# A change to a kernel

A Trainium2 kernel in raw Bass. Each change is traced through the code before it is run; then its result is given, and at the end why.

## The inputs

From the reference program:

~~~python
D_MODEL = 1024
BATCH = 1
SEQ = 256
DEPTH = 2
CHUNK = 64
N_META = 16
Q_BLOCK = 128
EPS = 1e-6
ROPE_THETA = 10000.0
RET_HEADS = 4
RET_QK_DIM = 128
RET_V_DIM = 128
RET_QK_W = RET_HEADS * RET_QK_DIM
RET_WIDTH = RET_HEADS * RET_V_DIM
MLA_HEADS = 4
MLA_NOPE = 128
MLA_ROPE = 64
MLA_V = 128
MLA_Q_RANK = 256
MLA_KV_RANK = 128
MLA_WIDTH = MLA_HEADS * MLA_V
MIX_WIDTH = RET_WIDTH + MLA_WIDTH
IN_SIZES = (RET_QK_W, RET_QK_W, RET_WIDTH, RET_WIDTH, MLA_Q_RANK, MLA_KV_RANK, MLA_ROPE)
D_IN = sum(IN_SIZES)
IN_SPLITS = tuple(int(s) for s in np.cumsum(IN_SIZES)[:-1])
D_FF = 3584
N_EXPERTS = 8
TOP_K = 2
N_DENSE = (DEPTH + 1) // 2
N_MOE = DEPTH // 2
kernel_name = "hybrid_retention_mla_moe_chunk_causal"
_drawn_inputs = setup_inputs
def setup_inputs(seed: int = 0) -> dict:
    key = jax.random.key(seed)
    ks = jax.random.split(key, 24)
    f32 = jnp.float32
    def nrm(k, shape, fan_in):
        return jax.random.normal(k, shape, f32) * (fan_in ** -0.5)
    def gain(k, shape):
        return 1.0 + 0.02 * jax.random.normal(k, shape, f32)
    return {
        "x": jax.random.normal(ks[0], (BATCH, SEQ, D_MODEL), f32),
        "meta_tokens": jax.random.normal(ks[1], (N_META, D_MODEL), f32),
        "attn_norm": gain(ks[2], (DEPTH, D_MODEL)),
        "w_in": nrm(ks[3], (DEPTH, D_MODEL, D_IN), D_MODEL),
        "q_norm": gain(ks[4], (DEPTH, MLA_Q_RANK)),
        "w_uq": nrm(ks[5], (DEPTH, MLA_Q_RANK, MLA_HEADS * (MLA_NOPE + MLA_ROPE)), MLA_Q_RANK),
        "kv_norm": gain(ks[6], (DEPTH, MLA_KV_RANK)),
        "w_ukv": nrm(ks[7], (DEPTH, MLA_KV_RANK, MLA_HEADS * (MLA_NOPE + MLA_V)), MLA_KV_RANK),
        "ret_out_gain": gain(ks[8], (DEPTH, RET_WIDTH)),
        "mla_out_gain": gain(ks[9], (DEPTH, MLA_WIDTH)),
        "w_out": nrm(ks[10], (DEPTH, MIX_WIDTH, D_MODEL), MIX_WIDTH),
        "ffn_norm": gain(ks[11], (DEPTH, D_MODEL)),
        "dense_w_gate": nrm(ks[12], (N_DENSE, D_MODEL, D_FF), D_MODEL),
        "dense_w_up": nrm(ks[13], (N_DENSE, D_MODEL, D_FF), D_MODEL),
        "dense_w_down": nrm(ks[14], (N_DENSE, D_FF, D_MODEL), D_FF),
        "router_w": nrm(ks[15], (N_MOE, D_MODEL, N_EXPERTS), D_MODEL),
        "moe_w_gate": nrm(ks[16], (N_MOE, N_EXPERTS, D_MODEL, D_FF), D_MODEL),
        "moe_w_up": nrm(ks[17], (N_MOE, N_EXPERTS, D_MODEL, D_FF), D_MODEL),
        "moe_w_down": nrm(ks[18], (N_MOE, N_EXPERTS, D_FF, D_MODEL), D_FF),
        "final_norm": gain(ks[19], (D_MODEL,)),
    }
def setup_inputs(seed=0):
    import zlib
    import numpy as np
    out = dict(_drawn_inputs(seed))
    spreads = {}
    factors = {'ret_out_gain': 4.641, 'final_norm': 8.163, 'q_norm': 3.572, 'ffn_norm': 3.396}
    for name, (base, spread) in spreads.items():
        noise = np.random.default_rng([zlib.crc32(name.encode()), seed]).standard_normal(out[name].shape)
        drawn = base * np.exp(spread * noise) if base else spread * noise
        out[name] = __import__('jax').numpy.asarray(drawn.astype(out[name].dtype))
    for name, factor in factors.items():
        out[name] = (out[name] * factor).astype(out[name].dtype)
    return out
~~~

## The kernel

This version passes the check below. Parts that the changes do not touch are left out, as marked.

~~~python
from contextlib import ExitStack
import numpy as np
import concourse.bass as bass
from concourse import mybir
F32 = mybir.dt.float32
F32R = mybir.dt.float32r
I32 = mybir.dt.int32
ALU = mybir.AluOpType
ACT = mybir.ActivationFunctionType
AX = mybir.AxisListType
P = 128
D = 1024
DK = D // P
META = 16
FRAMES = 256
# ... lines 16 to 18 left out
HEADS = 4
QR, KVR = 256, 128
ROPE = 64
SCALE = (P + ROPE) ** -0.5
DFF = 3584
EXPERTS = 8
# ... lines 25 to 30 stand in the diff
UNIT = 2048
SLOTS = 6
HSLOTS = 3
MOE_SLOTS = SLOTS + 2 * HSLOTS
UQ_COLS, UKV_COLS = 1536, 1024
DECAY, MASK = 384, 416
T1_COLS, T2_COLS = HEADS * DECAY + MASK, L
ATTN_UNITS = 18
CHUNKS = DFF // 256
FFN_UNITS = 3 * CHUNKS
DENSE_AT = ATTN_UNITS
ATTN1_AT = ATTN_UNITS + FFN_UNITS
MOE_AT = 2 * ATTN_UNITS + FFN_UNITS
FF_GROUPS = 4
FQ = DFF // (4 * FF_GROUPS)
FF_TILES = 4 * FQ // P
EXPERT_UNITS = FF_GROUPS * (DK + (FF_TILES + 1) // 2)
N_UNITS = MOE_AT + EXPERTS * EXPERT_UNITS
ROUNDS = -(-FRAMES // CAP)
PASSES = ROUNDS * EXPERTS
SLOT_COLS = PASSES + 1
# ... lines 52 to 56 left out
C_ID = 4 * L
C_TRI, C_IOTA = C_ID + P, C_ID + 2 * P
C_LOW = C_IOTA + P
C_ROW = C_LOW + EXPERTS * EXPERTS
# ... lines 61 to 86 left out
FFN_POS = {key: n for n, key in enumerate(FFN_ORDER)}
MOE_ORDER = moe_order()
MOE_POS = {key: m for m, key in enumerate(MOE_ORDER)}
def moe_cols(key):
    return 8 * FQ if key[0] == "w" else D * min(2, FF_TILES - 2 * key[2])
def is_direct(n):
    return (n - (ATTN1_AT if n >= ATTN1_AT else 0)) in DIRECT
PIECES = [(0, slice(j * 512, (j + 1) * 512), j, j == 3) for j in range(4)]
PIECES += [(1, slice(j * 1024, (j + 1) * 1024), 3, j == 1) for j in range(2)]
SPLIT_OF = {}
DIRECT_OF = {}
for _n in range(MOE_AT):
    _t = DIRECT_OF if is_direct(_n) else SPLIT_OF
    _t[_n] = len(_t)
MOE_SPLIT = len(SPLIT_OF)
UNIT_OF = {v: k for k, v in SPLIT_OF.items()}
def build(nc, stream, h0, gains, router_w, fnorm, consts, out):
    with ExitStack() as ctx:
        def sb(name, shape, dt=F32):
            return ctx.enter_context(nc.sbuf_tensor(name, shape, dt))
        def sem(name):
            return ctx.enter_context(nc.semaphore(name))
        ring_at = -(-nc.sbuf_base // 32) * 32
        ring = sb("ring", [P, SLOTS, UNIT])
        w_hi = sb("w_hi", [P, HSLOTS, UNIT], F32R)
        w_lo = sb("w_lo", [P, HSLOTS, UNIT], F32R)
        moe_ring = nc.alloc_sbuf_tensor_at("moe_ring", [P, MOE_SLOTS, UNIT], F32, offset=ring_at)
        hT = sb("hT", [P, DK, L])
        sq = sb("sq", [P, 8 * L])
        sq3 = sq[:, :].rearrange("p (k t) -> p k t", k=8)
        scratch = sb("scratch", [P, SCRATCH])
        parts = sb("parts", [P, 24 * L], F32R)
# ... lines 119 to 124 left out
        g_sb = sb("g_sb", [P, G_COLS])
        c_sb = sb("c_sb", [P, C_COLS])
        rw_sb = sb("rw_sb", [P, DK, EXPERTS])
        rw_gain = sb("rw_gain", [P, DK, EXPERTS])
        ones = sb("ones", [P, P])[:, :]
        warm = sb("warm", [P, 1])
        eps_sb = sb("eps_sb", [P, 1])
        nmx = sb("nmx", [P, HEADS, 3])
        sums = sb("sums", [P, HEADS, 3])
        rounds_sb = sb("rounds_sb", [P, 2], I32)
        r_row = sb("r_row", [P, L])
        cos_r, sin_r = sb("cos_r", [P, L]), sb("sin_r", [P, L])
        slot_sb = sb("slot_sb", [P, TILES_OF, SLOT_COLS, 3], I32)
        slot_gate = sb("slot_gate", [P, SLOT_COLS, TILES_OF])
        slot_norm = sb("slot_norm", [P, SLOT_COLS, TILES_OF])
# ... lines 140 to 145 stand in the diff
        hn_rows = nc.dram_tensor("hn_rows", (FRAMES, D), F32).ap()
        acc_rows = nc.dram_tensor("acc_rows", (FRAMES + CAP, D), F32).ap()
        slot_rows = nc.dram_tensor("slot_rows", (CAP * SLOT_COLS, 3), I32).ap()
        at = [0]
        def carve(n):
            a = scratch[:, at[0]:at[0] + n]
            at[0] += n
            assert at[0] <= SCRATCH, at[0]
            return a
        def carve3(a, b):
            return carve(a * b).rearrange("p (a b) -> p a b", a=a)
# ... lines 157 to 159 left out
        qpe, kpe, ckv, cq = carve3(2, L), carve(L), carve(L), carve3(2, L)
        raw = carve3(3, L)
        turned = rg[:, 0:3, :]
        rot = carve(L)
# ... lines 164 to 171 left out
        G = carve3(2, CAP)
        graded = carve(512)
        route = carve3(EXPERTS, 2)
        far = carve3(2, EXPERTS)
        logit, sel, gate = carve3(2, EXPERTS), carve3(2, EXPERTS), carve3(2, EXPERTS)
        cmp_a, cmp_b = carve3(2 * EXPERTS, EXPERTS), carve3(2 * EXPERTS, EXPERTS)
# ... lines 178 to 184 stand in the diff
        h_flat = hT[:, :, :].rearrange("p k t -> p (k t)")
        xt = h_flat[:, 0:TILES_OF * DK * TOK].rearrange("p (s c) -> p s c", s=TILES_OF)
        a_moe = h_flat[:, TILES_OF * DK * TOK:TILES_OF * (DK * TOK + FQ)].rearrange("p (s c) -> p s c", s=TILES_OF)
        ht = carve(FF_GROUPS * TILES_OF * FQ).rearrange("p (b s c) -> p b s c", b=FF_GROUPS, s=TILES_OF)
        assert at[0] <= GAIN_AT
        gain_row = scratch[:, GAIN_AT:GAIN_AT + D]
# ... lines 191 to 195 left out
        place = scratch[:, GAIN_AT + 2 * D:GAIN_AT + 2 * D + 2 * EXPERTS].rearrange("p (t e) -> p t e", t=2)
# ... lines 197 to 200 left out
        banks = ctx.enter_context(nc.psum_tensor("bank", [P, 8, 512], F32))
        bank = [banks[:, i, :] for i in range(8)]
        slot_in = [sem(f"slot_in{i}") for i in range(MOE_SLOTS)]
        direct_used, split_hi, split_lo, w_used = sem("direct_used"), sem("split_hi"), sem("split_lo"), sem("w_used")
# ... lines 205 to 220 left out
        sc_done, sc_free, p1_ready, exp_done, p2_ready = (
            sem("sc_done"), sem("sc_free"), sem("p1_ready"), sem("exp_done"), sem("p2_ready"))
        pt_done, pt_free, rs_done, decayed = sem("pt_done"), sem("pt_free"), sem("rs_done"), sem("decayed")
        silu_g, mix_ready, wo_done = sem("silu_g"), sem("mix_ready"), sem("wo_done")
        gu_done, silu_done, a_ready, d_done = sem("gu_done"), sem("silu_done"), sem("a_ready"), sem("d_done")
        link_sem = sem("vector_link")
# ... lines 227 to 233 stand in the diff
        g_ready, gt_done, xg_ready = sem("g_ready"), sem("gt_done"), sem("xg_ready")
        table_set, table_out, table_link, pair_set, slot_out, table_in = (
            sem("table_set"), sem("table_out"), sem("table_link"), sem("pair_set"), sem("slot_out"), sem("table_in"))
        ranked, gates_in = sem("ranked"), sem("gates_in")
        gates_ready, hn_out, rows_in, rows_set = sem("gates_ready"), sem("hn_out"), sem("rows_in"), sem("rows_set")
        acc_out, acc_in = sem("acc_out"), sem("acc_in")
# ... lines 240 to 244 left out
        def col(c, n=P):
            return c_sb[:, c:c + n]
        ident, tri = col(C_ID), col(C_TRI)
        def gain(c):
            return g_sb[:, c:c + 1]
        def slot(unit):
            return ring[:, unit % SLOTS, :]
        def moe_place(m):
            s = m % MOE_SLOTS
            if s < SLOTS:
                return s
            n = MOE_SPLIT - HSLOTS + (s - SLOTS) // 2
            return SLOTS + n % HSLOTS + HSLOTS * (s % 2)
        def moe_unit(m):
            return moe_ring[:, moe_place(m), 0:moe_cols(MOE_ORDER[m])]
        def moe_arrivals(m):
            return 16 * ((MOE_AT // SLOTS if m % MOE_SLOTS < SLOTS else 0) + m // MOE_SLOTS + 1)
        def arrived(eng, unit):
            eng.wait_ge(slot_in[unit % SLOTS], 16 * (unit // SLOTS + 1))
        def split(eng, unit):
            n = SPLIT_OF[unit]
            eng.wait_ge(split_lo, n + 1)
            return w_hi[:, n % HSLOTS, :], w_lo[:, n % HSLOTS, :]
# ... lines 268 to 285 left out
        def _(sp):
            def load(n, cols=UNIT):
                if n >= SLOTS:
                    old = n - SLOTS
                    if is_direct(old):
                        sp.wait_ge(direct_used, DIRECT_OF[old] + 1)
                    else:
                        sp.wait_ge(split_lo, SPLIT_OF[old] + 1)
                sp.dma_start(ring[:, n % SLOTS, 0:cols], stream[n, :, 0:cols]).then_inc(slot_in[n % SLOTS], 16)
            for u, c, i, end in PIECES:
                sp.dma_start(ring[:, u, c], stream[u, :, c]).then_inc(slot_in[u] if end else first_in[i], 16)
            load(2)
            load(3)
            sp.dma_start(c_sb[:, :], consts).then_inc(const_in, 16)
            sp.dma_start(rw_sb[:, :, :], router_w).then_inc(rw_in, 16)
            for n in range(4, MOE_AT):
                b = n - ATTN1_AT if n >= ATTN1_AT else n
                load(n, used_cols.get(b, UNIT) if b < ATTN_UNITS else UNIT)
# ... lines 304 to 330 stand in the diff
            sp.dma_start(out[0:P, :], res[:, 0, :]).then_inc(out_stored, 16)
            sp.wait_ge(res_ready, 2)
            sp.dma_start(out[P:2 * P, 0:512], res[:, 1, 0:512]).then_inc(out_stored, 16)
            sp.wait_ge(out_stored, 48)
        @block.gpsimd
        def _(pool):
# ... lines 337 to 343 left out
            g = g_sb[:, G_FFN + DK:G_FFN + 2 * DK].unsqueeze(2).to_broadcast([P, DK, EXPERTS])
            nc.gpsimd.tensor_tensor(rw_gain[:, :, :], rw_sb[:, :, :], g, ALU.mult).then_inc(rw_ready, 1)
            nc.gpsimd.iota(slot_sb[:, 0, :, 0:1], [[0, SLOT_COLS]], base=FRAMES, channel_multiplier=1).then_inc(table_set, 1)
# ... lines 347 to 351 left out
            pool.dma_start(slot_rows.rearrange("(c n) w -> c n w", c=CAP), slot_sb[0:CAP, 0, :, :]).then_inc(table_out, 16)
            pool.wait_ge(const_in, 16)
            pool.dma_start(acc_rows[FRAMES:FRAMES + CAP, :], c_sb[0:CAP, 0:D]).then_inc(acc_out, 16)
# ... lines 355 to 359 left out
            def step(ins):
                table_step[0] += 1
                ins.then_inc(table_link, 1)
                pool.wait_ge(table_link, table_step[0])
            def pick(dst, tmp, hot, values):
                step(nc.gpsimd.tensor_tensor(tmp, hot, values, ALU.mult))
                step(nc.gpsimd.tensor_tensor(tmp[:, :, 0:4], tmp[:, :, 0:4], tmp[:, :, 4:8], ALU.add))
                step(nc.gpsimd.tensor_tensor(tmp[:, :, 0:2], tmp[:, :, 0:2], tmp[:, :, 2:4], ALU.add))
                step(nc.gpsimd.tensor_tensor(dst, tmp[:, :, 0:1], tmp[:, :, 1:2], ALU.add))
            pool.wait_ge(ranked, 1)
            pick(v12[:, :, 0:1], gate, oh1, logit)
            pick(v12[:, :, 1:2], gate, oh2, logit)
            step(nc.gpsimd.tensor_tensor(v12[:, :, 2:3], v12[:, :, 1:2], v12[:, :, 0:1], ALU.subtract))
# ... lines 373 to 379 stand in the diff
            step(nc.gpsimd.tensor_scalar(slot_up2, slot_f, float(2 * CAP * SLOT_COLS), float(EXPERTS - CAP * SLOT_COLS), ALU.is_ge, ALU.mult))
            step(nc.gpsimd.tensor_tensor(slot_up, slot_f, slot_up, ALU.add))
            step(nc.gpsimd.tensor_tensor(slot_up, slot_up, slot_up2, ALU.add))
            step(nc.gpsimd.tensor_copy(tok_slot[:, :].rearrange("p (t i) -> p t i", t=2), slot_up))
            pair_gate = tok_pair[:, :, 1:2].bitcast(F32).rearrange("p (t i) n -> p t i n", t=2)
# ... lines 385 to 392 left out
            for n in range(4):
                pool.indirect_dma_start(
                    out=slot_rows, out_offset=bass.IndirectOffsetOnAxis(ap=tok_slot[:, n:n + 1], axis=0),
                    in_=tok_pair[:, n, :], in_offset=None).then_inc(slot_out, 16)
            pool.wait_ge(slot_out, 64)
            for q in range(4):
                pool.dma_start(slot_sb[TOK * q:TOK * (q + 1), :, :, :],
                               slot_rows.rearrange("(s t n) w -> t s n w", s=TILES_OF, t=TOK)).then_inc(table_in, 16)
            pool.wait_ge(table_in, 64)
            step(nc.gpsimd.tensor_copy(row_f[:, :, :].unsqueeze(3), slot_sb[:, :, :, 0:1]))
            step(nc.gpsimd.tensor_scalar(row_f[:, :, :], row_f[:, :, :], 4.0, col(C_QUARTER, 1), ALU.mult, ALU.add))
            step(nc.gpsimd.tensor_copy(row_of[:, :, :], row_f[:, :, :]))
            by_pass = slot_sb[:, :, :, :].rearrange("p s n w -> p n s w")
            nc.gpsimd.tensor_copy(slot_norm[:, 1:SLOT_COLS, :].unsqueeze(3), by_pass[:, 1:SLOT_COLS, :, 2:3].bitcast(F32)).then_inc(gates_ready, 1)
            nc.gpsimd.tensor_copy(slot_gate[:, :, :].unsqueeze(3), by_pass[:, :, :, 1:2].bitcast(F32)).then_inc(gates_ready, 1)
            step(nc.gpsimd.tensor_copy(slot_tok[:, :, 0, :].unsqueeze(3), by_pass[:, :, :, 0:1]))
            nc.gpsimd.tensor_scalar(slot_tok[:, :, 1, :], slot_tok[:, :, 0, :], float(P), None, ALU.subtract).then_inc(gates_ready, 1)
# ... lines 410 to 421 left out
            def rows_of(n):
                for s in range(TILES_OF):
                    pool.indirect_dma_start(
                        out=x_rows[:, s, :], out_offset=None, in_=hn_quarters,
                        in_offset=bass.IndirectOffsetOnAxis(ap=row_of[:, s, n:n + 1], axis=0),
                        bounds_check=4 * FRAMES - 1, oob_is_err=False).then_inc(rows_in, 16)
            def add_rows(n):
                for s in range(TILES_OF):
                    pool.wait_ge(ye_ready, TILES_OF * n + s + 1)
                    pool.indirect_dma_start(
                        out=acc_quarters, out_offset=bass.IndirectOffsetOnAxis(ap=row_of[:, s, n:n + 1], axis=0),
                        in_=ye[:, s, :], in_offset=None, compute_op=ALU.add).then_inc(acc_out, 16)
            def passes(first):
                for n in range(first, first + EXPERTS):
# ... lines 436 to 440 left out
            def take_back(count):
                pool.wait_ge(acc_out, 32 + 16 * TILES_OF * (count - 1))
                pool.dma_start(acc[:, :, :], acc_rows[0:FRAMES, :].rearrange("(t p) d -> p t d", t=2)).then_inc(acc_in, 16)
            passes(0)
            pool.wait_ge(rounds_ready, 1)
            rounds = pool.value_load(rounds_sb[0:1, 0:1], min_val=1, max_val=ROUNDS)
            with pool.If(rounds > 1):
                for r in range(1, ROUNDS):
                    passes(r * EXPERTS)
                take_back(PASSES)
            with pool.Else():
                take_back(EXPERTS)
# ... lines 453 to 466 stand in the diff
            def mm3(dst, sta, mov, start, stop, inc=None):
                mm(dst, sta[0], mov[0], start, False)
                mm(dst, sta[1], mov[0], False, False)
                mm(dst, sta[0], mov[1], False, stop, inc)
            def keep_clock(count, b=6):
                for _ in range(count):
                    mm(bank[b][:, 0:P], ones, ones, True, True)
            def square_sum(n):
                pe.wait_ge(sq_summed, n + 1)
                mm(norm_bank(n)[:, 0:L], ones, sq3[:, 3, :], True, True, ms_done)
            def attention(layer):
# ... lines 478 to 484 left out
                def proj(name, unit, half):
# ... lines 486 to 497 left out
                    if half:
                        used_up.append((w_used, 1))
                def proj_first(names):
# ... lines 501 to 505 left out
                    for k in range(DK):
                        if layer == 0 and k == DK - 2:
                            split(pe, u0)
                        elif layer == 0 and k % 2 == 0:
# ... lines 510 to 514 left out
                    used_up.append((w_used, 1))
                def ones_sum(name, srcs):
                    dst = rot_bank(name)
                    for i, x in enumerate(srcs):
                        mm(dst, ones, x, i == 0, i == len(srcs) - 1, out_done if i == len(srcs) - 1 else None)
                def up_q(name):
# ... lines 521 to 526 left out
                    for k in range(2):
                        mm(dst, w[:, k, tile * P:(tile + 1) * P], cq[:, k, f0:L], k == 0, k == 1, out_done if k else None)
# ... lines 529 to 661 left out
                def wo(d, heads, last):
                    w = [x.rearrange("p (k c) -> p k c", k=DK)[:, :, (d % 2) * P:(d % 2 + 1) * P]
                         for x in split(pe, u0 + U_WO + d // 2)]
                    for k in heads:
# ... lines 666 to 670 left out
                        inc = wo_done if last and k == 3 else mla_read if (d, k) == (DK - 1, DK - 1) else None
# ... lines 672 to 703 left out
            def logits(k0, k1):
# ... lines 705 to 707 left out
                for k in range(k0, k1):
                    pe.wait_ge(h_added, added + k + 1)
                    for t in range(2):
                        p0 = TILES[t][0]
                        mm(bank[6 + t][:, 0:EXPERTS], hT[:, k, p0:p0 + P], rw_gain[:, k, :],
# ... lines 713 to 720 left out
            def dense():
                def gate_up(c):
                    for j, kind in enumerate("gu"):
                        w = [x.rearrange("p (k c) -> p k c", k=DK) for x in split(pe, DENSE_AT + FFN_POS[kind, c])]
                        first = c == 0 and j == 0
# ... lines 726 to 729 left out
                        for k0, k1 in GROUPS if first else [(0, DK)]:
                            if first:
                                pe.wait_ge(row_ready, DK + k1)
                            for f in range(2):
                                for k in range(k0, k1):
                                    last = f == 1 and k == DK - 1
                                    mm3(bank[2 * j + f][:, 0:L], [x[:, k, f * P:(f + 1) * P] for x in w],
                                        row(1, k), k == 0, k == DK - 1, (gu_done if j else g_done) if last else None)
                        used_up.append((w_used, 1))
                        if first:
                            square_sum(1)
                def down(c):
# ... lines 742 to 751 left out
                    used_up.append((w_used, 1))
# ... lines 753 to 757 left out
            def routing():
# ... lines 759 to 761 left out
                mm(b[:, 0:8], tri, sel[:, 0, :], True, True)
                mm(b[:, 8:16], ones, sel[:, 0, :], True, False)
                mm(b[:, 8:16], tri, sel[:, 1, :], False, True, pos_done)
                mm(bank[3][:, 0:8], ones, sel[:, 0, :], True, False)
                mm(bank[3][:, 0:8], ones, sel[:, 1, :], False, True, total_done)
            def gather_first():
                pe.wait_ge(g_ready, 1)
                for half in range(2):
                    pe.wait_ge(gained_ready, 2 * half + 2)
                    for i in range(4):
                        for t in range(2):
                            d = 4 * half + i
# ... lines 774 to 790 stand in the diff
                                inc = None
                                if q == 3 and s == TILES_OF - 1:
                                    inc = w_used
# ... lines 794 to 819 stand in the diff
                        pe.wait_ge(ht_ready, it * (FF_GROUPS * TILES_OF) + TILES_OF * g + s + 1)
                        if s == TILES_OF - 1:
                            scatter_last(0)
                        for f in range(FF_TILES):
                            w = arrival(("d", g, f // 2)).rearrange("p (f n) -> p f n", n=D)
                            down_tile(g, f, s, w, y_tile if f == FF_TILES - 1 else None)
# ... lines 826 to 831 left out
                if last:
# ... lines 833 to 836 left out
            def scatter_last(s):
                pe.wait_ge(tokens_set, 1)
                pe.wait_ge(y_copied, s + 1)
                for half in range(2):
                    for t in range(2):
                        for q in (2 * half, 2 * half + 1):
                            r = slice(TOK * q, TOK * (q + 1))
# ... lines 844 to 848 left out
            pe.wait_ge(ones_set, 4)
            keep_clock(16)
            attention(0)
            dense()
            attention(1)
            keep_clock(5, 3)
# ... lines 855 to 864 stand in the diff
        @block.scalar
        def _(act):
            A = nc.scalar.activation
            def high(n):
                arrived(act, UNIT_OF[n])
                if n >= HSLOTS:
                    act.wait_ge(w_used, n - HSLOTS + 1)
                A(w_hi[:, n % HSLOTS, :], slot(UNIT_OF[n]), ACT.Copy).then_inc(split_hi, 1)
            def high_piece(piece):
                u, c, i, end = piece
                act.wait_ge(slot_in[u] if end else first_in[i], 16)
                A(w_hi[:, u, c], ring[:, u, c], ACT.Copy).then_inc(split_hi if end else first_hi, 1)
            def row_high(n, k):
                if n:
                    act.wait_ge(h_added, [0, 0, 8 + DK * (CHUNKS - 1)][n] + k + 1)
                elif k % 2 == 0:
# ... lines 881 to 889 left out
            def rows(n, late=(), mid=()):
                for k in range(DK):
# ... lines 892 to 899 left out
                    elif k == 6:
# ... lines 901 to 904 left out
            def attention(layer):
# ... lines 906 to 910 left out
                b = SPLIT_OF[base_of(layer)]
# ... lines 912 to 1054 left out
            def take_first(half):
                act.wait_ge(gt_done, half + 1)
                A(xt[:, :, half * P:(half + 1) * P].rearrange("p s (b t) -> p s b t", b=4),
                  bank[7 - half][:, 0:4 * CAP].rearrange("p (b s t) -> p s b t", b=4, s=TILES_OF), ACT.Copy).then_inc(xg_ready, 1 + half)
            def expert(it, final=False):
                A(norm_now[:, :], slot_norm[:, it, :], ACT.Copy).then_inc(norm_set, 1)
                act.wait_ge(norm_set, it + 1)
                for g in range(FF_GROUPS):
                    for s in range(TILES_OF):
                        if s < TILES_OF - 1:
                            act.wait_ge(e_gu, it * (FF_GROUPS * 2) + 2 * g + s + 1)
                        else:
                            act.wait_ge(w_used, it * EXPERT_UNITS + (MOE_SPLIT + MOE_POS["w", g, DK - 1] + 1))
                        if g:
                            act.wait_ge(e_af, it * (FF_GROUPS * TILES_OF) + TILES_OF * (g - 1) + s + 1)
                        A(sil_moe[:, s, :], bank[UP_BANKS[g][s]][:, 0:FQ], ACT.Silu, scale=norm_now[:, s:s + 1]).then_inc(e_silu, 1)
                if final:
                    return
                act.wait_ge(gates_ready, 3)
                act.wait_ge(acc_out, it * (16 * TILES_OF) + 32)
                for s in range(TILES_OF):
                    if s < TILES_OF - 1:
                        act.wait_ge(y_done, it * 2 + s + 1)
                    else:
                        act.wait_ge(w_used, it * EXPERT_UNITS + (MOE_SPLIT + EXPERT_UNITS))
                    A(ye[:, s, :], bank[DOWN_BANKS[s]][:, 0:256], ACT.Copy, scale=slot_gate[:, it, s:s + 1]).then_inc(ye_ready, 1)
                A(warm[:, :], eps_sb[:, :], ACT.Copy).then_inc(y_free, 1)
# ... lines 1082 to 1112 left out
            act.wait_ge(rounds_ready, 1)
            act.wait_ge(table_set, 5)
            last = act.value_load(rounds_sb[0:1, 1:2], min_val=EXPERTS - 1, max_val=PASSES - 1)
# ... lines 1116 to 1141 left out
        def _(dve):
            V = nc.vector
            chain = [0]
            def link(ins, inc=None):
                if inc is not None:
                    ins.then_inc(inc, 1)
                    dve.wait_ge(inc, 1)
                    return
                chain[0] += 1
                ins.then_inc(link_sem, 1)
                dve.wait_ge(link_sem, chain[0])
            def low(n):
                dve.wait_ge(split_hi, n + 1)
                V.tensor_tensor(w_lo[:, n % HSLOTS, :], slot(UNIT_OF[n]), w_hi[:, n % HSLOTS, :].bitcast(F32),
                                ALU.subtract).then_inc(split_lo, 1)
            def low_piece(piece):
                u, c, i, end = piece
                dve.wait_ge(split_hi if end else first_hi, (u if end else i) + 1)
                V.tensor_tensor(w_lo[:, u, c], ring[:, u, c], w_hi[:, u, c].bitcast(F32),
                                ALU.subtract).then_inc(split_lo if end else first_lo, 1)
            def row_low(n, k):
                dve.wait_ge(row_hi, n * DK + k + 1)
                high_part, low_part = row(n, k)
                V.scalar_tensor_tensor(out=low_part, in0=hT[:, k, :], scalar=row_gain(n, k), in1=high_part.bitcast(F32),
                                       op0=ALU.mult, op1=ALU.subtract).then_inc(row_ready, 1)
            def half_squares(n):
                dve.wait_ge(sq_ready, n * DK + 4)
                V.tensor_tensor(sq3[:, 2:4, :], sq3[:, 0:2, :], sq3[:, 2:4, :], ALU.add).then_inc(half_summed, 1)
            def sum_squares(n):
# ... lines 1171 to 1174 left out
                V.tensor_tensor(sq3[:, 3, :], sq3[:, 2, :], sq3[:, 3, :], ALU.add).then_inc(sq_summed, 1)
# ... lines 1176 to 1178 left out
            def attention(layer):
# ... lines 1180 to 1182 left out
                def rope(r):
# ... lines 1184 to 1204 left out
                    else:
                        V.tensor_tensor(dst, dst, rot[:, c], ALU.add).then_inc(rope_done, 1)
# ... lines 1207 to 1239 left out
                def rest_latent(half):
# ... lines 1241 to 1243 left out
                    V.tensor_tensor(dst, qn[:, x, f0:L], high_part.bitcast(F32), ALU.subtract).then_inc(mix_ready, 1)
                def rest(h):
                    dve.wait_ge(mix_hi, 6 * layer + h + 3)
                    high_part, dst = [x[:, h, f0:L] for x in ret_parts[layer]]
                    V.tensor_tensor(dst, qT[:, h, f0:L], high_part.bitcast(F32), ALU.subtract).then_inc(mix_ready, 1)
# ... lines 1249 to 1259 left out
                V.tensor_tensor(std[:, 0:2, :], std[:, 0:2, :], std[:, 2:3, :].to_broadcast([P, 2, L]), ALU.add).then_inc(mean_ready, 1)
# ... lines 1261 to 1322 left out
                for d in range(DK):
# ... lines 1324 to 1327 left out
                    V.tensor_tensor(hT[:, d, p0:L], hT[:, d, p0:L], bank[(d + 4) % 8][:, p0:L], ALU.add).then_inc(h_added, 1)
# ... lines 1329 to 1349 left out
            def dense():
                def add(c, ds):
                    for d in ds:
# ... lines 1353 to 1355 left out
                        V.tensor_tensor(hT[:, d, :], hT[:, d, :], bank[4 + d % 4][:, 0:L], ALU.add).then_inc(h_added, 1)
                for m, (kind, c) in enumerate(FFN_ORDER):
                    n = SPLIT_OF[DENSE_AT] + m + HSLOTS
# ... lines 1359 to 1362 left out
                    if kind == "u":
                        dve.wait_ge(silu_done, c + 1)
                        link(V.tensor_tensor(sil_dense, sil_dense, r_row[:, :].unsqueeze(1).to_broadcast([P, 2, L]), ALU.mult))
# ... lines 1366 to 1370 left out
                        if c:
                            add(c - 1, range(4))
                        dve.wait_ge(a_hi_ready, c + 1)
                        V.tensor_tensor(ad_lo[c % 2], a_dense, ad_hi[c % 2].bitcast(F32), ALU.subtract).then_inc(a_ready, 1)
                        if c:
                            add(c - 1, range(4, 8))
                    if m < FFN_UNITS - 2:
                        low(n)
                for d in range(DK):
                    add(CHUNKS - 1, (d,))
# ... lines 1381 to 1383 left out
            def routing():
                E = EXPERTS
                dve.wait_ge(lg_done, 1)
                for t in range(2):
                    x = V.tensor_copy(logit[:, t, :], bank[6 + t][:, 0:E])
                link(x)
                la = logit.unsqueeze(2).to_broadcast([P, 2, E, E])
                lb = logit.unsqueeze(3).to_broadcast([P, 2, E, E])
                earlier = col(C_LOW, E * E).rearrange("p (a b) -> p a b", a=E).unsqueeze(1).to_broadcast([P, 2, E, E])
                ca, cb = [x.rearrange("p (t a) b -> p t a b", t=2) for x in (cmp_a, cmp_b)]
                V.tensor_tensor(ca, la, lb, ALU.is_gt)
                link(V.tensor_tensor(cb, la, lb, ALU.is_equal))
                link(V.tensor_tensor(cb, cb, earlier, ALU.mult))
                link(V.tensor_tensor(ca, ca, cb, ALU.add))
                link(V.tensor_reduce(rank, ca, axis=AX.X, op=ALU.add))
                link(V.tensor_scalar(sel, rank, 2.0, None, ALU.is_lt), sel_ready)
                dve.wait_ge(tok_square, 4)
                V.tensor_tensor(dev_tok[:, :, 2:3], dev_tok[:, :, 0:1], dev_tok[:, :, 1:2], ALU.add).then_inc(tok_sum, 1)
                V.tensor_scalar(far, sel, -4096.0, 4096.0, ALU.mult, ALU.add)
                V.tensor_scalar(oh1, rank, 0.0, None, ALU.is_equal)
                link(V.tensor_scalar(oh2, rank, 1.0, None, ALU.is_equal), ranked)
                dve.wait_ge(pos_done, 1)
                for t in range(2):
                    x = V.tensor_tensor(route[:, 0:E, t], far[:, t, :], bank[2][:, t * E:(t + 1) * E], ALU.add)
                link(x)
                dve.wait_ge(tok_std, 1)
                link(V.reciprocal(dev_tok[:, :, 3:4], dev_tok[:, :, 2:3]))
                for t in range(2):
# ... lines 1412 to 1428 stand in the diff
                a = acc[:, t, half * 512:(half + 1) * 512].rearrange("p (q c) -> p q c", q=2)
                V.tensor_tensor(a, a, banks[:, 2 * half:2 * half + 2, t * 256:(t + 1) * 256], ALU.add).then_inc(acc_added, 1)
            def expert(it, final=False):
                if final:
                    dve.wait_ge(hn_out, 16)
                    for s in range(TILES_OF):
                        for t in range(2):
                            x = V.tensor_scalar(into_tokens[:, s, t * P:(t + 1) * P], col(C_IOTA), slot_tok[:, it, t, s:s + 1],
                                                slot_gate[:, it, s:s + 1], ALU.is_equal, ALU.mult)
                    x.then_inc(tokens_set, 1)
                for g in range(FF_GROUPS):
                    for s in range(TILES_OF):
                        n = TILES_OF * g + s + 1
                        dve.wait_ge(e_silu, it * (FF_GROUPS * TILES_OF) + n)
                        V.scalar_tensor_tensor(out=a_moe[:, s, :], in0=bank[UP_BANKS[g][s]][:, FQ:2 * FQ], scalar=slot_norm[:, it, s:s + 1],
                                               in1=sil_moe[:, s, :], op0=ALU.mult, op1=ALU.mult).then_inc(e_af, 1)
                        dve.wait_ge(e_af, it * (FF_GROUPS * TILES_OF) + n)
                        V.transpose(ht[:, g, s, :], a_moe[:, s, :]).then_inc(ht_ready, 1)
                if final:
                    return
                dve.wait_ge(w_used, it * EXPERT_UNITS + (MOE_SPLIT + MOE_POS["w", FF_GROUPS - 1, DK - 1] + 1))
                dve.wait_ge(gates_ready, 3)
                dve.wait_ge(rows_in, it * (16 * TILES_OF) + 16 * TILES_OF)
                for s in range(TILES_OF):
                    V.transpose(xt[:, s, :], x_rows[:, s, :]).then_inc(xg_ready, 1)
            link(V.memset(rot, 0.0))
# ... lines 1455 to 1466 left out
            low(SPLIT_OF[DENSE_AT] + 2)
            dense()
            low(SPLIT_OF[ATTN1_AT] + 1)
            half_squares(2)
            sum_squares(2)
            low(SPLIT_OF[ATTN1_AT] + 2)
            attention(1)
            routing()
            dve.wait_ge(rounds_ready, 1)
            dve.wait_ge(table_set, 5)
            last = dve.value_load(rounds_sb[0:1, 1:2], min_val=EXPERTS - 1, max_val=PASSES - 1)
            with dve.Fori(0, last) as it:
                expert(it)
            expert(last, final=True)
            def eps_of(t):
                dve.wait_ge(fsq, t + 1)
                V.tensor_scalar(fin[:, t, 2:3], fin[:, t, 0:1], EPS, None, ALU.add).then_inc(fin_eps, 1)
# ... lines 1484 to 1596 left out
~~~

## The check

Each version is built for the chip and then run in the instruction-level simulator with its race detector on. The run must end, and the outputs must be finite and agree with the reference within bounds. A version can fail by a data race, a semaphore race, a deadlock, NaN or inf, wrong values, a read of memory that it has not written, or a refusal by the build. The simulator fills memory that was never written with NaN and refuses most reads of bytes that still belong to an earlier tile.

## Change 1, to the kernel above

~~~diff
--- before.py
+++ after.py
@@ -25,6 +25,7 @@
 CAP = 96
 TOK = 32
 TILES_OF = CAP // TOK
+SMALL = CAP - TOK
 BIG = 1e30
 SCRATCH = 13632
 GAIN_AT = 10144
@@ -140,6 +141,9 @@
         slot_tok = sb("slot_tok", [P, SLOT_COLS, 2, TILES_OF])
         row_f = sb("row_f", [P, TILES_OF, SLOT_COLS])
         row_of = sb("row_of", [P, TILES_OF, SLOT_COLS], I32)
+        order_sb = sb("order_sb", [P, EXPERTS, 1], I32)
+        at_pass = sb("at_pass", [P, EXPERTS])
+        key, least, smallest = sb("key", [P, EXPERTS]), sb("least", [P, EXPERTS]), sb("smallest", [P, 4])
         norm_now = sb("norm_now", [P, TILES_OF])
         tok_pair = sb("tok_pair", [P, 4, 3], I32)
         tok_slot = sb("tok_slot", [P, 4], I32)
@@ -178,7 +182,7 @@
         rank = carve3(2, EXPERTS)
         oh1, oh2 = carve3(2, EXPERTS), carve3(2, EXPERTS)
         v12 = carve3(2, 4)
-        cnt = carve(4)
+        cnt, v_total = carve(4), carve(EXPERTS)
         fin = carve3(2, 4)
         res = carve3(2, D)
         dev_tok = carve3(2, 4)
@@ -227,7 +231,7 @@
         lg_done, sel_ready, pos_done = sem("lg_done"), sem("sel_ready"), sem("pos_done")
         gexp_in, gexp_out = sem("gexp_in"), sem("gexp_out")
         tok_done, tok_free = sem("tok_done"), sem("tok_free")
-        rounds_ready = sem("rounds_ready")
+        rounds_ready, order_ready = sem("rounds_ready"), sem("order_ready")
         e_gu, e_silu, e_af, total_done = sem("e_gu"), sem("e_silu"), sem("e_af"), sem("total_done")
         ht_ready, y_done, y_free = sem("ht_ready"), sem("y_done"), sem("y_free")
         ye_ready, sc_out, acc_added = sem("ye_ready"), sem("sc_out"), sem("acc_added")
@@ -304,27 +308,31 @@
                 if n == ATTN1_AT + U_T2:
                     sp.wait_ge(rope_done, 2 * N_ROPES)
                     sp.dma_start(gain_row, fnorm[:, 1, :]).then_inc(gain_in, 16)
-            def load_round(r):
-                with sp.Fori(0, EXPERTS) as e:
-                    it = r * EXPERTS + e
-                    for m, key in enumerate(MOE_ORDER):
-                        if m < SLOTS:
-                            old = MOE_AT - SLOTS + m
-                            if is_direct(old):
-                                sp.wait_ge(direct_used, DIRECT_OF[old] + 1)
-                            else:
-                                sp.wait_ge(split_lo, SPLIT_OF[old] + 1)
-                        elif m < MOE_SLOTS:
-                            sp.wait_ge(w_used, MOE_SPLIT - HSLOTS + (m - SLOTS) // 2 + 1)
-                        sp.wait_ge(w_used, it * EXPERT_UNITS + (MOE_SPLIT + m - MOE_SLOTS + 1))
-                        sp.dma_start(moe_unit(m), stream[e * EXPERT_UNITS + (MOE_AT + m), :, 0:moe_cols(key)]).then_inc(
-                            slot_in[m % MOE_SLOTS], 16)
-            load_round(0)
+            def load_expert(it, e):
+                for m, key in enumerate(MOE_ORDER):
+                    if m < SLOTS:
+                        old = MOE_AT - SLOTS + m
+                        if is_direct(old):
+                            sp.wait_ge(direct_used, DIRECT_OF[old] + 1)
+                        else:
+                            sp.wait_ge(split_lo, SPLIT_OF[old] + 1)
+                    elif m < MOE_SLOTS:
+                        sp.wait_ge(w_used, MOE_SPLIT - HSLOTS + (m - SLOTS) // 2 + 1)
+                    sp.wait_ge(w_used, it * EXPERT_UNITS + (MOE_SPLIT + m - MOE_SLOTS + 1))
+                    sp.dma_start(moe_unit(m), stream[e * EXPERT_UNITS + (MOE_AT + m), :, 0:moe_cols(key)]).then_inc(
+                        slot_in[m % MOE_SLOTS], 16)
+            def load_others(r):
+                with sp.Fori(1, EXPERTS) as n:
+                    load_expert(r * EXPERTS + n, sp.value_load(order_sb[0:1, n, :], min_val=1, max_val=EXPERTS - 1))
+            load_expert(0, 0)
+            sp.wait_ge(order_ready, 1)
+            load_others(0)
             sp.wait_ge(rounds_ready, 1)
             rounds = sp.value_load(rounds_sb[0:1, 0:1], min_val=1, max_val=ROUNDS)
             with sp.If(rounds > 1):
                 with sp.Fori(1, rounds) as r:
-                    load_round(r)
+                    load_expert(r * EXPERTS, 0)
+                    load_others(r)
             with sp.Else():
                 sp.nop()
             sp.wait_ge(res_ready, 1)
@@ -373,7 +381,8 @@
             pool.wait_ge(g_ready, 1)
             nc.gpsimd.tensor_tensor(v12[:, :, 2:3], v12[:, :, 2:3], dev_tok[:, :, 3:4], ALU.mult).then_inc(gexp_in, 1)
             step(nc.gpsimd.tensor_scalar(place, route[:, 0:EXPERTS, 0:2].rearrange("p e t -> p t e"), float(SLOT_COLS), None, ALU.mult))
-            step(nc.gpsimd.tensor_tensor(place, place, col(C_IOTA, EXPERTS).unsqueeze(1).to_broadcast([P, 2, EXPERTS]), ALU.add))
+            pool.wait_ge(order_ready, 1)
+            step(nc.gpsimd.tensor_tensor(place, place, at_pass[:, :].unsqueeze(1).to_broadcast([P, 2, EXPERTS]), ALU.add))
             pick(slot_f[:, :, 0:1], placed, oh1, place)
             pick(slot_f[:, :, 1:2], placed, oh2, place)
             step(nc.gpsimd.tensor_scalar(slot_up, slot_f, float(CAP * SLOT_COLS), float(EXPERTS - CAP * SLOT_COLS), ALU.is_ge, ALU.mult))
@@ -453,14 +462,14 @@
         @block.tensor
         def _(pe):
             used_up = []
-            def release(i, inc):
+            def release(i, inc, count=1):
                 if inc is not None:
-                    i.then_inc(inc, 1)
+                    i.then_inc(inc, count)
                 elif used_up:
                     i.then_inc(*used_up.pop(0))
                 return i
-            def mm(dst, lhsT, rhs, start, stop, inc=None):
-                return release(nc.tensor.matmul(dst, lhsT, rhs, start=start, stop=stop), inc)
+            def mm(dst, lhsT, rhs, start, stop, inc=None, count=1):
+                return release(nc.tensor.matmul(dst, lhsT, rhs, start=start, stop=stop), inc, count)
             def turn(dst, src, inc=None):
                 n = src.shape[0]
                 return release(nc.tensor.transpose(dst, src, ident[0:n, 0:n]), inc)
@@ -774,17 +783,21 @@
                             mm(bank[7 - half][:, i * CAP:(i + 1) * CAP], res[:, t, d * P:(d + 1) * P], G[:, t, :], t == 0, t == 1,
                                gt_done if i == 3 and t == 1 else None)
                 pe.wait_ge(tok_free, 4)
-            def expert(it, last=False):
+            def expert(it, last=False, tiles=range(TILES_OF), first=False):
                 def arrival(key):
                     m = MOE_POS[key]
                     pe.wait_ge(slot_in[m % MOE_SLOTS], it * (16 * EXPERT_UNITS // MOE_SLOTS) + moe_arrivals(m))
                     return moe_unit(m)
+                def both(s):
+                    return s + 1 if s == tiles[0] else 1
                 def up(g):
+                    if first and g == 1:
+                        pe.wait_ge(order_ready, 1)
                     if g == 0:
                         pe.wait_ge(xg_ready, it * TILES_OF + TILES_OF)
                     for k in range(DK):
                         w = arrival(("w", g, k)).rearrange("p (q c) -> p q c", q=4)
-                        for s in range(TILES_OF):
+                        for s in tiles:
                             if k == 0 and TILES_OF * g + s >= 5:
                                 pe.wait_ge(e_af, it * (FF_GROUPS * TILES_OF) + TILES_OF * g + s - 4)
                             for q in range(4):
@@ -794,26 +807,26 @@
                                 elif q == 3 and k == DK - 1:
                                     inc = e_gu
                                 mm(bank[UP_BANKS[g][s]][TOK * q:TOK * (q + 1), 0:2 * FQ], xt[:, s, k * TOK:(k + 1) * TOK],
-                                   w[:, q, :], k == 0, k == DK - 1, inc)
-                def down_tile(g, f, s, w, inc=None):
+                                   w[:, q, :], k == 0, k == DK - 1, inc, both(s) if inc is e_gu else 1)
+                def down_tile(g, f, s, w, inc=None, count=1):
                     for q in range(4):
                         mm(bank[DOWN_BANKS[s]][TOK * q:TOK * (q + 1), 0:256], ht[:, g, s, f * TOK:(f + 1) * TOK],
                            w[:, f % 2, q * 256:(q + 1) * 256], g == 0 and f == 0, g == FF_GROUPS - 1 and f == FF_TILES - 1,
-                           inc if q == 3 else None)
+                           inc if q == 3 else None, count)
                 def down(g):
                     for f in range(FF_TILES):
                         w = arrival(("d", g, f // 2)).rearrange("p (f n) -> p f n", n=D)
-                        for s in range(TILES_OF):
+                        for s in tiles:
                             if f == 0:
                                 pe.wait_ge(ht_ready, it * (FF_GROUPS * TILES_OF) + TILES_OF * g + s + 1)
-                                if g == 0 and s == 0:
+                                if g == 0 and s == tiles[0]:
                                     pe.wait_ge(y_free, it + 1)
                             inc = None
                             if s == TILES_OF - 1 and (f % 2 or f == FF_TILES - 1):
                                 inc = w_used
                             elif g == FF_GROUPS - 1 and f == FF_TILES - 1:
                                 inc = y_done
-                            down_tile(g, f, s, w, inc)
+                            down_tile(g, f, s, w, inc, both(s) if inc is y_done else 1)
                 def down_by_tiles():
                     g = FF_GROUPS - 1
                     for s in range(TILES_OF):
@@ -855,10 +868,10 @@
             routing()
             keep_clock(2, 6)
             gather_first()
+            for it in range(EXPERTS - 2):
+                expert(it, tiles=range(TILES_OF - SMALL // TOK, TILES_OF) if it == 1 else range(TILES_OF), first=it == 0)
             pe.wait_ge(rounds_ready, 1)
             last = pe.value_load(rounds_sb[0:1, 1:2], min_val=EXPERTS - 1, max_val=PASSES - 1)
-            for it in range(EXPERTS - 2):
-                expert(it)
             with pe.Fori(EXPERTS - 2, last) as it:
                 expert(it)
             expert(last, last=True)
@@ -1412,17 +1425,38 @@
                     x = V.tensor_scalar(G[:, t, :], col(C_IOTA, CAP), route[:, 0, t:t + 1], dev_tok[:, t, 3:4],
                                         ALU.is_equal, ALU.mult)
                 x.then_inc(g_ready, 1)
-                dve.wait_ge(total_done, 1)
-                link(V.tensor_reduce(cnt[:, 0:1], bank[3][:, 0:8], axis=AX.X, op=ALU.max))
-                V.tensor_scalar(cnt[:, 1:2], cnt[:, 0:1], float(CAP), float(PASSES - EXPERTS), ALU.is_gt, ALU.mult)
-                link(V.tensor_scalar(cnt[:, 2:3], cnt[:, 0:1], float(CAP), float(ROUNDS - 1), ALU.is_gt, ALU.mult))
                 gained(1)
-                V.tensor_scalar(rounds_sb[:, 1:2], cnt[:, 1:2], EXPERTS - 1.0, None, ALU.add)
-                V.tensor_scalar(rounds_sb[:, 0:1], cnt[:, 2:3], 1.0, None, ALU.add).then_inc(rounds_ready, 1)
                 dve.wait_ge(gexp_out, 1)
                 link(V.tensor_scalar(v12[:, :, 3:4], v12[:, :, 2:3], 1.0, None, ALU.add))
                 link(V.reciprocal(v12[:, :, 3:4], v12[:, :, 3:4]))
                 V.tensor_tensor(v12[:, :, 2:3], v12[:, :, 2:3], v12[:, :, 3:4], ALU.mult).then_inc(gates_in, 1)
+                ordering()
+            def ordering():
+                E = EXPERTS
+                number, total = col(C_IOTA, E), bank[3][:, 0:E]
+                which, behind, next_up = smallest[:, 0:1], smallest[:, 1:2], smallest[:, 2:3]
+                V.memset(at_pass[:, 0:1], 0.0)
+                dve.wait_ge(total_done, 1)
+                link(V.scalar_tensor_tensor(out=key[:, :], in0=total, scalar=float(E), in1=number, op0=ALU.mult, op1=ALU.add))
+                link(V.tensor_reduce(smallest[:, 3:4], key[:, 1:E], axis=AX.X, op=ALU.min))
+                link(V.tensor_scalar(least[:, :], key[:, :], smallest[:, 3:4], None, ALU.is_equal))
+                V.scalar_tensor_tensor(out=v_total, in0=least[:, :], scalar=float(CAP - SMALL), in1=total, op0=ALU.mult, op1=ALU.add)
+                link(V.tensor_tensor(key[:, :], least[:, :], number, ALU.mult))
+                V.tensor_reduce(cnt[:, 0:1], v_total, axis=AX.X, op=ALU.max)
+                link(V.tensor_reduce(which, key[:, :], axis=AX.X, op=ALU.add))
+                V.tensor_scalar(behind, which, -1.0, float((CAP - SMALL) * SLOT_COLS + 1), ALU.mult, ALU.add)
+                V.tensor_scalar(next_up, which, 1.0, None, ALU.add)
+                V.tensor_scalar(cnt[:, 1:2], cnt[:, 0:1], float(CAP), float(PASSES - EXPERTS), ALU.is_gt, ALU.mult)
+                V.tensor_scalar(cnt[:, 2:3], cnt[:, 0:1], float(CAP), float(ROUNDS - 1), ALU.is_gt, ALU.mult)
+                link(V.tensor_scalar(key[:, :], number, which, None, ALU.is_lt))
+                V.tensor_scalar(rounds_sb[:, 1:2], cnt[:, 1:2], EXPERTS - 1.0, None, ALU.add)
+                V.tensor_scalar(rounds_sb[:, 0:1], cnt[:, 2:3], 1.0, None, ALU.add).then_inc(rounds_ready, 1)
+                V.tensor_scalar(v_total, number, next_up, None, ALU.is_lt)
+                link(V.tensor_tensor(key[:, :], key[:, :], number, ALU.add))
+                link(V.tensor_tensor(order_sb[:, :, 0], number, v_total, ALU.subtract))
+                V.scalar_tensor_tensor(out=at_pass[:, 1:E], in0=least[:, 1:E], scalar=behind, in1=key[:, 1:E],
+                                       op0=ALU.mult, op1=ALU.add)
+                link(V.tensor_copy(order_sb[:, 1, :], which), order_ready)
             def add_out(j):
                 t, half = j % 2, j // 2
                 dve.wait_ge(sc_out, half + 1)
~~~

### Trace

1. The hunks in order.
   - `SMALL = CAP - TOK` is 64.
   - New SBUF tensors are `order_sb`, `at_pass`, `key`, `least` and `smallest`.
   - The scratch carve gains `v_total`, 8 columns.
   - A semaphore `order_ready` is added.
   - SP loads expert 0 statically, then experts by `order_sb`.
   - Pool adds `at_pass` in place of the iota to `place`.
   - `release` and `mm` take a `count`.
   - PE's `expert` takes `tiles` and `first`; `e_gu` and `y_done` may rise by 2.
   - PE runs passes 0 to 5 unrolled before `rounds_ready`.
   - DVE moves the total and rounds work into `ordering()`, after `gates_in`.

2. Space. The new tensors cost 4*32 + 16 = 144 bytes per partition. Scratch grows by 32 bytes before `assert at[0] <= GAIN_AT`. Some carve lines are left out, so the margin cannot be formed.

3. Is the order arithmetic right? `key = total*8 + number` is unique per expert, since the iota differs modulo 8. The minimum is over columns 1 to 7, and `is_equal` over all eight columns can match only one of them. Take `which` = 3. After `is_lt` and the add, `key` is 1, 2, 3, 3, 4, 5, 6, 7. `behind` = 32*25 + 1 - 3 = 798 (ROUNDS 3, PASSES 24, SLOT_COLS 25). Thus `at_pass` is 0, 2, 3, 801, 4, 5, 6, 7. Column 0 comes from the memset. Expert 3 gets pass 1 with its position raised by 32. `order_sb` = number - (number < 4) gives -1, 0, 1, 2, 4, 5, 6, 7; column 1 is then overwritten by 3. SP reads columns 1 to 7: 3, 1, 2, 4, 5, 6, 7. These agree with `at_pass`, and column 0 is never read. With `which` = 7 the columns give 7, 1, 2, ..., 6, also consistent.

4. Does overflow still work? A slot of position 96 or more becomes pass + 8, position - 96. For the smallest expert the raised position is compared, and `v_total = least*32 + total` is what decides `rounds_sb`, so 65 or more tokens there run the later rounds. The greatest raised position is 255 + 32 = 287, below 288, so three rounds suffice. Pass 9 fetches the same expert through `load_others`, and PE runs all tiles there.

5. Do the small pass's rows fall in the computed tiles? `"(s t n) w -> t s n w"` makes slot row c tile c // 32. Positions 32 to 95 are tiles 1 and 2, and `range(3 - 2, 3)` is 1, 2. They agree.

6. Operands and hazards on DVE. The two instructions reading `total` from bank 3 each take only one PSUM tensor; the third reader, the old reduce, is gone. In `ordering()`, each consumer follows a `link` on its producer or on a later instruction: `v_total` and the new `key` precede the linked `key` multiply, then the reduces run; `cnt[:, 0:1]` precedes the link on `which`; `behind`, `next_up` and the `cnt` flags precede the link on `key`. The second `v_total` precedes the link before the subtract. `order_sb[:, :, 0]` is linked before column 1 is rewritten. The Trainium skill's Vector engine page warns that a same-engine read-after-write needs a semaphore or an intervening instruction; the links supply it. `order_ready` is on the last copy, behind the `at_pass` write in the same FIFO.

7. Does the shadowed name `key` break anything? `load_expert` binds its own `key` in its loop, and `arrival(key)` has a parameter. `ordering` sees the tensor. No clash shows.

8. Can the moved waits make a cycle? `ordering()` needs `total_done` (PE routing) and stands after `gexp_out`, which needs Pool's `gexp_in`. Pool raises that before `pool.wait_ge(order_ready, 1)`. SP issues expert 0's 48 loads first; those stall on PE, PE at g = 1 stalls on `order_ready`, and DVE needs no MoE weights to reach it. ACT's and DVE's loops wait for `rounds_ready`, now raised later. ACT's line raising `gexp_out` is left out, so its place before ACT's `rounds_ready` wait is not seen; no printed line makes a cycle.

9. Bank 3: PE formerly waited `rounds_ready` before any expert. Now `up(0)` may run while DVE reads `bank[3]`. `UP_BANKS` is left out. The wait `e_af >= it*12 + n - 4` for n >= 5 shows that the bank of tile n last held tile n - 5, so five banks rotate; `up(0)` touches the first three and `up(1)` the next two behind `if first and g == 1: pe.wait_ge(order_ready, 1)`. Which of them is bank 3 is unseen. `first` is true only at it = 0, and that is enough because the totals are read once. The token banks are covered by `gained_ready` and `tok_free`.

10. Counts for pass 1, base `e_gu` 8. At g = 0, s = 1's last matmul adds `both(1)` = 2, giving 10; ACT waits for 9 then 10. At g = 3 it reaches 16. `y_done` goes 2 to 4; ACT waits for 3 then 4. Tile 2 still raises `w_used`, once per k and per d unit, 32 + 16 = 48. Pass 2 starts from 16 and 4, as expected. For full passes `both` is 1 on tiles 0 and 1. All increments of each semaphore come from PE, whose matmuls complete in order.

11. ACT and DVE still process tile 0 in pass 1. Does that collide with PE? Phantom n = 0 reads the bank that n = 5 writes, and PE waits `e_af` >= 13 first. Phantom 3's bank is next written by n = 8, waiting for 16. Phantom 6's bank is that of n = 11, waiting for 19. Phantom 9's bank is next used in pass 2, after `xg_ready` 9, which DVE raises after its last `e_af`. Each was written in pass 0 or earlier in pass 1, so values are stale yet finite. No cycle: each phantom's `e_gu` comes from tile 1 of the same group, and each PE wait is on an earlier group.

12. Phantom output: `ye` tile 0 reads `DOWN_BANKS[0]`, holding pass 0's sums. Pass 2 writes that bank only after `y_free` 3, and `s == tiles[0]` keeps the same guard for pass 1 on tile 1. Its slot rows keep the iota default of FRAMES + channel, so the add lands in the spare rows of `acc_rows`, not in a frame.

13. SP registers: `value_load(order_sb[0:1, n, :])` reads an int32 after `order_ready`. The stream index uses e, the waits use it, which are now rightly separate: arrivals on PE depend on the pass only. A later round uses `r*EXPERTS` with expert 0.

14. Weighing. No fault is found in the printed lines. The riskiest new access is DVE's read of `bank[3]` beside PE's early passes, closed by the wait at g = 1 provided bank 3 is not among the first three up banks. The other unseen points are the scratch margin and ACT's `gexp_out` position. The forecast is a pass.

Verdict before the run: it passes the check (chance of passing: 82 in 100).

### Result

The version passed the check. It also gave the right result on a Trainium2 chip.

## Why change 1 passed

A near version failed with a data race:

~~~text
PsumBankConflict: PSUM bank conflict (core 0): PE WRITE(bank) and the earlier DVE READ(bank) both use PSUM bank 3, partitions 0-31, and nothing orders them: the earlier instruction is DVE instruction #569 and engine PE is only synchronized with DVE instructions through #561.
[cut]
~~~

From that version to this one:

~~~diff
--- before.py
+++ after.py
@@ -784,5 +784,5 @@
                                gt_done if i == 3 and t == 1 else None)
                 pe.wait_ge(tok_free, 4)
-            def expert(it, last=False, tiles=range(TILES_OF)):
+            def expert(it, last=False, tiles=range(TILES_OF), first=False):
                 def arrival(key):
                     m = MOE_POS[key]
@@ -792,4 +792,6 @@
                     return s + 1 if s == tiles[0] else 1
                 def up(g):
+                    if first and g == 1:
+                        pe.wait_ge(order_ready, 1)
                     if g == 0:
                         pe.wait_ge(xg_ready, it * TILES_OF + TILES_OF)
@@ -868,5 +870,5 @@
             gather_first()
             for it in range(EXPERTS - 2):
-                expert(it, tiles=range(TILES_OF - SMALL // TOK, TILES_OF) if it == 1 else range(TILES_OF))
+                expert(it, tiles=range(TILES_OF - SMALL // TOK, TILES_OF) if it == 1 else range(TILES_OF), first=it == 0)
             pe.wait_ge(rounds_ready, 1)
             last = pe.value_load(rounds_sb[0:1, 1:2], min_val=EXPERTS - 1, max_val=PASSES - 1)
~~~

The change replaces DVE's one read of `bank[3]` by two (`total`), and places them in `ordering()`, after `gates_in`. It also moves PE's `pe.wait_ge(rounds_ready, 1)` behind passes 0 to 5. In the passing kernel before, the one read stood ahead of `gained(1)`, and PE waited on `rounds_ready` before any expert pass. After the move neither protects the bank.

The new wait does: `if first and g == 1: pe.wait_ge(order_ready, 1)`. `order_ready` is raised by the last instruction of `ordering()`. That instruction follows `link`s placed after both reads of `total`.

The near version lacks exactly these lines. Its message names a PE write to bank 3, partitions 0-31, against DVE #569, with PE synchronized only through #561. Partitions 0-31 fit an expert matmul's q = 0 output. The message does not print the instructions; likely #569 is one of the two `total` reads, and the PE write one of group 1's up matmuls.

The deciding rule is on the PSUM page: two engines must not touch one bank and quadrant without ordering, whatever the columns. The message reports a breach of it.

`UP_BANKS` is left out, so that the first three tiles avoid bank 3 is inferred from the pass. Pass 0 alone needs the wait, because the totals are read once.

The trace in hindsight. The forecast was right. Step 9 decided it: it saw the lost `rounds_ready` order, the rotation over five banks, and the `order_ready` wait at g = 1. The counts agree when redone: 48 units per expert, `e_gu` 8 to 16, `y_done` 2 to 4, `e_af` waits 13, 16 and 19, and largest raised position 287 below 288.

Step 9 left open whether `UP_BANKS` puts bank 3 among the first three tiles; step 2 the scratch margin; step 8 where ACT raises `gexp_out`. The pass settles all three for the checked version. Whether later rounds ran is not shown.

To carry over. When a consumer wait is moved later so that TensorE starts sooner, list each PSUM bank that another engine still reads and find the wait that orders that read before TensorE's first write to the bank.
